# A change to a kernel

A Trainium2 kernel in raw Bass. Each change is traced through the code before it is run; then its result is given, and at the end why.

## The inputs

From the reference program:

~~~python
D_MODEL = 1024
BATCH = 1
SEQ = 512
DEPTH = 1
D_MIX = D_MODEL
ATTN_HEAD_DIM = 64
ATTN_HEADS = (D_MIX // 2) // ATTN_HEAD_DIM
ATTN_KV_HEADS = 2
ATTN_WIDTH = ATTN_HEADS * ATTN_HEAD_DIM
ATTN_KV_WIDTH = ATTN_KV_HEADS * ATTN_HEAD_DIM
WINDOW = 128
BLOCK = 128
ROPE_THETA = 10000.0
GLA_HEADS = 4
GLA_WIDTH = D_MIX - ATTN_WIDTH
GLA_DV = GLA_WIDTH // GLA_HEADS
GLA_DK = GLA_DV // 2
GLA_QK_WIDTH = GLA_HEADS * GLA_DK
GLA_GATE_RANK = 16
GLA_GATE_TAU = 16.0
GLA_CHUNK = 64
D_FF = 2816
PLE_DIM = 256
EPS = 1e-6
IN_SIZES = (ATTN_WIDTH, ATTN_KV_WIDTH, ATTN_KV_WIDTH,
            GLA_QK_WIDTH, GLA_QK_WIDTH, GLA_WIDTH, GLA_GATE_RANK, GLA_WIDTH)
D_IN = sum(IN_SIZES)
DEPTH_2 = 2
CHUNK = 64
Q_BLOCK = 128
ROPE_THETA_2 = 500000.0
ROPE_FRACTION = 4
NORM_EPS = 1e-6
N_MIXERS = 2
DIFF_HEAD_DIM = 64
DIFF_HEADS = D_MODEL // (2 * DIFF_HEAD_DIM)
DIFF_V_DIM = 2 * DIFF_HEAD_DIM
DSA_HEAD_DIM = 64
DSA_HEADS = D_MODEL // DSA_HEAD_DIM
DSA_Q_RANK = D_MODEL // 4
def setup_inputs(seed=0):
    out = dict(first_inputs(seed))
    for name, value in second_inputs(seed + 1).items():
        if name != "x":
            out[name + "_2"] = value
    return out
def setup_inputs(seed=0):
    import zlib
    import numpy as np
    out = dict(_drawn_inputs(seed))
    spreads = {}
    factors = {'q_norm': 7.131,
     'k_norm': 6.378,
     'attn_sinks': 7.237,
     'gla_b_gate': 2.745,
     'ple_gate_norm': 4.716,
     'norm_mix_2': 2.681,
     'norm_mlp_2': 2.733,
     'diff_q_norm_2': 5.074,
     'diff_k_norm_2': 5.011,
     'diff_lam_k1_2': 6.801,
     'diff_subln_2': 4.07,
     'dsa_cq_norm_2': 7.723,
     'dsa_q_norm_2': 8.0,
     'dsa_k_norm_2': 8.0}
    for name, (base, spread) in spreads.items():
        noise = np.random.default_rng([zlib.crc32(name.encode()), seed]).standard_normal(out[name].shape)
        drawn = base * np.exp(spread * noise) if base else spread * noise
        out[name] = __import__('jax').numpy.asarray(drawn.astype(out[name].dtype))
    for name, factor in factors.items():
        out[name] = (out[name] * factor).astype(out[name].dtype)
    return out
~~~

## The kernel

This version passes the check below. Parts that the changes do not touch are left out, as marked.

~~~python
from contextlib import ExitStack
import math
import numpy as np
import concourse.bass as bass
from concourse import mybir
F32 = mybir.dt.float32
F32R = mybir.dt.float32r
BF16 = mybir.dt.bfloat16
I32 = mybir.dt.int32
U8 = mybir.dt.uint8
ALU = mybir.AluOpType
ACT = mybir.ActivationFunctionType
AX = mybir.AxisListType
P = 128
D = 1024
S = 512
KT = D // P
NT = S // P
BC = 256
EPS = 1e-6
BIG = 1e30
# ... lines 22 to 38 left out
def constants():
# ... lines 40 to 42 left out
    sel = np.zeros((P, 3, 46), np.float32)
# ... lines 44 to 65 left out
    first = np.where(kj < P, -BIG, band).astype(np.float32)
# ... lines 67 to 78 left out
    at, n = {}, 0
# ... lines 80 to 97 left out
def program(nc, io, out):
    at = plan()
    NB = at["end"]
    ctx = ExitStack()
    with ctx:
# ... lines 103 to 105 left out
        def sem(name):
            if name not in sems:
                sems[name] = ctx.enter_context(nc.semaphore(name))
            return sems[name]
# ... lines 110 to 116 left out
        KB = KT * S * 4
# ... lines 118 to 125 left out
        xg2_hi, xg2_lo, h2_hi, h2_lo, free_x2, free_h2 = h_hi, h_lo, xg_hi, xg_lo, free_h, free_x
# ... lines 127 to 129 left out
        rstd_tok = sb("rstd_tok", [P, NT])
        buf_a = sb("buf_a", [P, 2, S])
        buf_b = sb("buf_b", [P, 2, S])
        buf_c = sb("buf_c", [P, 2, S])
# ... lines 134 to 136 left out
        sq = alias("sq", [P, 2, S], F32, 4 * KB + 2 * S * 4)
        rs_hi = alias("rs_hi", [P, S], F32R, 4 * KB + S * 4)
        rs_part = nc.alloc_sbuf_tensor_at("rs_part", [P, 2, P], F32R, offset=buf_d_at)
        rs_sq = sb("rs_sq", [P, P])
# ... lines 141 to 148 left out
        gcol = sb("gcol", [P, 8])
        ident = sb("ident", [P, P])
        ident_bf = sb("ident_bf", [P, P], BF16)
        sel = sb("sel", [P, 3, 46])
# ... lines 153 to 157 left out
        eps = sb("eps", [P, 1])
        one = sb("one", [P, 1])
        sm = sb("sm", [P, 96])
        sums3 = sb("sums3", [P, 2, 8])
        recip3 = sb("recip3", [P, 2, 8])
        rs_q = sb("rs_q", [P, NT, 2 * KT])
# ... lines 164 to 176 stand in the diff
        PACK = {"dq": 0, "dk": 2, "qi": 4, "kx": 5, "sq": 6, "sk": 8}
        def packed(r):
            return sem(f"rope_in{r % 2}"), 32 * (r // 2 + 1) - (16 if r % 2 and r >= PACK["kx"] else 0)
        def turned_back(r):
# ... lines 181 to 194 left out
        def hi(e, c, j=0):
            if c >= NB:
                return
            e.wait_ge(sem(f"landed{c % 2}"), 16 * j + 16 * (c // 2 + 1))
            if c >= 2:
                e.wait_ge(sem("pe_blk"), 2 * j + (c - 1))
            n = used(c)
            e.activation(w_hi[:, c % 2, 0:n], w_raw[:, c % 2, 0:n], ACT.Copy).then_inc(sem("hi_done"), 1)
        def lo(e, c, j=0):
            if c >= NB:
                return
            e.wait_ge(sem("hi_done"), 2 * j + (c + 1))
            n = used(c)
            e.tensor_tensor(w_lo[:, c % 2, 0:n], w_raw[:, c % 2, 0:n], w_hi[:, c % 2, 0:n].bitcast(F32),
                            ALU.subtract).then_inc(sem("lo_done"), 1)
        def two(c, m):
            return bank[2 * (c % 2) + m]
# ... lines 212 to 221 left out
        gq = arena[:, 3584:4608].rearrange("p (k t) -> p k t", t=S)
# ... lines 223 to 230 left out
        v2 = arena[:, 4096:8192].rearrange("p (n f) -> p n f", n=NT)
        q2 = free_h2[:, 0:KT, :]
# ... lines 233 to 235 left out
        cq = free_h2[:, 0:2, :]
        kw = free_h2[:, 2, :]
        index_score = [None, free_h2[:, 13, :], free_h2[:, 12, :], free_h2[:, 14:16, 256:512]]
        p0 = [b[:, :, :] for b in (buf_c, buf_d)]
# ... lines 240 to 272 left out
        GN = {
            "gq": dict(tiles=[(aq[:, t, :], t, t, gcol[:, 0:1]) for t in range(4)] + [(ak, 4, 4, gains[:, G_KN:G_KN + 1])],
                       pairs=[aq[:, 0:2, :], aq[:, 2:4, :], ak.unsqueeze(1)], sel=0),
            "dq": dict(tiles=[(q2[:, t, :], q2[:, t, :], t, gcol[:, 1:2]) for t in range(KT)], sel=0,
                       pairs=[q2[:, 2 * i:2 * i + 2, :] for i in range(4)]),
            "dk": dict(tiles=[(k2[:, t, :], k2[:, t, :], t, gains[:, G_DK:G_DK + 1]) for t in range(KT)], sel=0,
                       pairs=[k2[:, 2 * i:2 * i + 2, :] for i in range(4)]),
            "kx": dict(tiles=[(kw, ki, 0, None)], pairs=[kw.unsqueeze(1)], sel=0),
            "sk": dict(tiles=[(k2[:, t, :], k2[:, t, :], t, gains[:, G_SK:G_SK + 1]) for t in range(KT)], sel=0,
                       pairs=[k2[:, 2 * i:2 * i + 2, :] for i in range(4)]),
            "sq": dict(tiles=[(None, None, t, None) for t in range(KT)], sel=0,
# ... lines 284 to 297 stand in the diff
            return bank[6 + i % 2]
        def xg(p):
            return (xg_hi, xg_lo) if p < 4 else (xg2_hi, xg2_lo)
        def hidden(p):
            return (h_hi, h_lo) if p < 4 else (h2_hi, h2_lo)
# ... lines 303 to 307 left out
        def _(sp):
# ... lines 309 to 319 left out
            def row(r, src):
# ... lines 321 to 378 left out
                    sp.wait_ge(sem("pe_blk"), at["mix"])
# ... lines 380 to 391 left out
            sp.wait_ge(sem("pe_blk"), at["wout1"] + 1)
# ... lines 393 to 447 left out
            sp.wait_ge(sem("evac"), c + 4)
# ... lines 449 to 490 left out
        def _(pe):
            def mm(out, lhsT, rhs, start=True, stop=True):
                return pe.matmul(out, lhsT, rhs, start=start, stop=stop)
            def mm3(out, w, a, first, last):
                mm(out, w[0], a[0], first, False)
                mm(out, w[0], a[1], False, False)
                return mm(out, w[1], a[0], False, last)
            def begin(c, j=0):
                wait_lo(pe, c, j)
                if c >= 2 or not isinstance(j, int):
                    pe.wait_ge(sem("evac"), 2 * j + (c - 1))
            def wtile(c, k, m, width=P):
                at0 = k * BC + m * P
                return w_hi[:, c % 2, at0:at0 + width], w_lo[:, c % 2, at0:at0 + width]
            def blk(c, j=0, a=(xg_hi, xg_lo), nk=KT, ms=(0, 1), waits={}, after=None):
                begin(c, j)
                for k in range(nk):
                    for s_, v in waits.get(k, ()):
                        pe.wait_ge(s_, v)
                    for m in ms:
                        last = mm3(two(c, m), wtile(c, k, m), (a[0][:, k, :], a[1][:, k, :]), k == 0, k == nk - 1)
                    if k == nk - 1:
                        last.then_inc(sem("pe_blk"), 1)
                    if after:
                        after(k)
            def tok_part(c, m, width, per_bank, after=None, a=(xg_hi, xg_lo), mid=None):
                for t in range(NT):
                    dst = two(c, m + t // per_bank)[:, (t % per_bank) * width:(t % per_bank + 1) * width]
                    ts = slice(t * P, (t + 1) * P)
# ... lines 520 to 524 left out
                        last.then_inc(sem("pe_blk"), 1)
                    if after:
                        after(t)
            def tok_blk(c, after=None, a=(xg_hi, xg_lo), mid=None):
                begin(c)
                tok_part(c, 0, BC, 2, after, a, mid)
# ... lines 531 to 540 left out
            def ffn(name, groups, p, gated, between=None, before_down=None, last_down=None):
                for g, tiles in enumerate(groups):
# ... lines 543 to 556 left out
                    waits = {0: [(sem("h_done"), h0 + tiles // 2 - 1)], tiles - 2: [(sem("h_done"), h0 + tiles // 2)]}
                    c = at[name, g, "down"]
                    if last_down and g == len(groups) - 1:
                        last_down(c, waits)
                        continue
                    with pe.Fori(0, 2) as j:
                        for s in range(2):
                            blk(c + s, j, hidden(p), tiles, waits=waits)
                    if between and g < 2:
                        between(g)
            def gn_stat(name, i):
                d = GN[name]
                pe.wait_ge(*((sem("q_sq"), i + 1) if name == "sq" else use(name, "_sq", i + 1)))
                if i == 0 and use(name, "_rms")[1]:
                    pe.wait_ge(*use(name, "_rms"))
                for j in range(d["pairs"][i].shape[1]):
# ... lines 573 to 579 stand in the diff
                pe.wait_ge(*use("gq", "_nrm", i + 1))
                if i >= 2:
                    pe.wait_ge(*use("gq", "_sin", i - 1))
                mm(bank[4 + i % 2], rot[:], buf_a[:, i % 2, :]).then_inc(use("gq", "_rot")[0], 1)
            def gn_step(name, i, rope=False):
                idx = GN[name]["tiles"][i][2]
                if i == 0:
                    pe.wait_ge(*use(name, "_rs", 1))
                if (name, i) == ("sk", 0):
                    pe.wait_ge(sem("dot_relu"), 24)
                before = use(name, "_nrm", i - 1)
                if before[1] > 0:
                    pe.wait_ge(*before)
                dst = spread_bank(i)
                mm(dst, spread[:, idx * P:(idx + 1) * P], rs_hi[:]).then_inc(use(name, "_bc")[0], 1)
                if rope and i >= 1:
                    rotate(i - 1)
            def rope_turn(r):
                pe.wait_ge(*packed(r))
                if r:
                    pe.wait_ge(sem("rope_sin"), r)
                mm(bank[5], rot[:], buf_a[:, r % 2, :]).then_inc(sem("rope_rot"), 1)
# ... lines 602 to 628 left out
                            last.then_inc(sem("pe_blk"), 1)
# ... lines 630 to 654 left out
            pe.wait_ge(sem("evac"), c + 4)
# ... lines 656 to 663 left out
            def a1_scores(u):
# ... lines 665 to 674 left out
                for b in range(2):
                    n = 2 * (u % 2) + b
                    for half in range(2):
                        hs = slice(HD * half, HD * half + HD)
                        keys = ak if half == kv else ak_swap
                        first = P if n == 0 else 0
# ... lines 681 to 710 left out
            pe.wait_ge(sem("evac"), c + 10)
# ... lines 712 to 787 left out
            def wout(name, p, waits, first=0):
                for i in range(first, 4):
                    blk(at[name] + i, a=hidden(p), waits=waits if i == 0 else {})
# ... lines 791 to 806 left out
            last.then_inc(sem("pe_blk"), 1)
            wout1_half(1, range(4, KT)).then_inc(sem("pe_blk"), 1)
# ... lines 809 to 853 left out
            def diff_k3(k):
                if k == 6:
                    rope_turn(1)
                if k == 7:
                    gn_stat("dk", 2)
            blk(c, a=xg(4), waits=xg_waits(4))
            stats(4)
            blk(c + 1, a=xg(4))
            for i in range(1, 4):
                blk(c + 1 + i, a=xg(4), after=diff_q_stats(i))
            blk(c + 5, a=xg(4), after=diff_k1)
            blk(c + 6, a=xg(4), after=diff_k2)
            blk(c + 7, a=xg(4), after=diff_k3)
# ... lines 867 to 877 stand in the diff
                    if u >= 2:
                        pe.wait_ge(*use(name, "_exp", u - 1))
                    if dsa:
                        if g == 0:
                            pe.wait_ge(sem("kmask_done"), n)
                        if u < 2:
                            pe.wait_ge(sem("evac"), c + 11 + u)
                    elif u in (0, 16):
                        pe.wait_ge(*turned_back(PACK["dk"] + u // 16))
                    for cc in range(2):
                        hs = slice(HD * cc, HD * cc + HD)
                        mm(score_bank(u, cc)[:, 0:w], q2[hs, g, n * P:(n + 1) * P], k2[hs, g, 0:w], True, False)
                    for cc in range(2):
                        dst = score_bank(u, cc)
                        if dsa:
                            last = mm(dst[:, 0:w], ident_bf[:], kmask[:, n - 1, 0:w], False, True)
                        else:
                            last = mm(dst[:, n * P:w], ident_bf[:], chunk_mask, False, True)
                    last.then_inc(use(name, "_s")[0], 1)
# ... lines 897 to 915 left out
                def values(u):
# ... lines 917 to 922 left out
                    elif u % NT == 0 and u >= 2 * NT:
                        pe.wait_ge(*use(name, "_oc", u // NT - 1))
# ... lines 925 to 933 left out
                def spread_sums(q):
# ... lines 935 to 939 left out
                    for i in range(8):
                        cc = i % 2
                        last = mm(bank[7][HD * cc:HD * cc + HD, i // 2 * P:(i // 2 + 1) * P],
                                  recip3[:, q % 2, i:i + 1].to_broadcast([P, HD]), ident[:])
                    last.then_inc(sem("a3_spread"), 1)
# ... lines 945 to 952 stand in the diff
                for u in range(len(units)):
                    if u + 2 < len(units):
                        scores(u + 2)
                    transposes(u)
                    if dsa and u % NT == 3:
# ... lines 958 to 974 stand in the diff
                for hh in heads:
                    u = 8 * (n - 1) + hh
                    if u == 0:
                        pe.wait_ge(*turned_back(PACK["qi"]))
                        pe.wait_ge(*turned_back(PACK["kx"]))
# ... lines 980 to 983 left out
                    mm(bank[6 + u % 2][:, 0:(n + 1) * P], qi[hs, hh // 2, n * P:(n + 1) * P],
                       ki[hs, 0:(n + 1) * P]).then_inc(sem("dots"), 1)
            def up(c, n_tiles, width, after=None):
                begin(c)
                pe.wait_ge(*use("cq", "_out", 2))
                for t in range(n_tiles):
# ... lines 990 to 995 left out
                    last.then_inc(sem("up_mm") if t < n_tiles - 1 else sem("pe_blk"), 1)
# ... lines 997 to 999 left out
                pe.wait_ge(sem("evac"), c + 3)
# ... lines 1001 to 1058 left out
                pe.wait_ge(sem("evac"), c + 10 + 2 * h)
# ... lines 1060 to 1100 left out
            pe.wait_ge(sem("evac"), c + 12)
            pairs_attention("a3", True)
            wout("wout3", 7, {4 * i: [use("a3", "_oc", 5 + i)] for i in range(2)})
            def last_blocks(c, waits):
# ... lines 1105 to 1117 left out
                        pe.wait_ge(sem("evac"), c + 2)
# ... lines 1119 to 1128 left out
                for t in range(NT):
                    dst = last_bank(c + 3, t)[:, 0:BC]
                    ts = slice(t * P, (t + 1) * P)
# ... lines 1132 to 1137 left out
                                pe.wait_ge(sem("evac"), c + 3)
# ... lines 1139 to 1147 left out
        def _(act):
            def a(out_, in_, f, **kw):
                return act.activation(out_, in_, f, **kw)
# ... lines 1151 to 1162 left out
            def ffn(name, groups, p, gated, p_next, between=None, before_down=None):
                stats(p)
                for g, tiles in enumerate(groups):
# ... lines 1166 to 1170 left out
                        act.wait_ge(sem("evac"), 2 * j + (c + 1))
# ... lines 1172 to 1177 left out
                    def square_pair(j, first=False):
                        if first:
                            hi(act, c + 2, j)
                        for s_ in range(2):
                            act.wait_ge(sem("hmul"), 2 * j + (h0 + s_ + 1))
                            a(hidden(p)[0][:, bass.ds(4 * j + 2 * s_, 2), :], buf_d[:], ACT.Copy).then_inc(sem("h_hi_done"), 1)
# ... lines 1184 to 1195 left out
                    for i in range(4):
                        if g == len(groups) - 1 and p_next is not None:
                            act.wait_ge(sem("evac"), c + i + 1)
                            fin(p_next, 2 * i)
                            fin(p_next, 2 * i + 1)
                        hi(act, c + 2 + i)
                    if between and g < 2:
                        between(g)
            def sqrt_table():
# ... lines 1205 to 1218 stand in the diff
                    a(dst[:, o, :], scaled(name, i), ACT.Copy).then_inc(use(name, "_hi")[0], 1)
            def tables(k):
                act.wait_ge(sem("angles"), k + 1)
                a(sin_t[:], sin_t[:], ACT.Sin)
                a(cos_t[:], cos_t[:], ACT.Sin).then_inc(sem("tables"), 1)
            def setup(g):
# ... lines 1225 to 1227 left out
                a(sm[:, 74:76], bank[6][:, 0:2], ACT.Exp).then_inc(sem("lam_exp"), 1)
# ... lines 1229 to 1241 left out
            def a1_exp(u):
                so = 16 * (u % 2)
# ... lines 1244 to 1246 left out
                for i in range(4):
                    a(a1_p(u)[:, i // 2, (i % 2) * 256:(i % 2 + 1) * 256],
                      bank[a1_bank(u) + i // 2][:, (i % 2) * 256:(i % 2 + 1) * 256], ACT.Exp,
                      bias=sm[:, so + 4 + i:so + 5 + i], accum_out=sm[:, so + 8 + i:so + 9 + i])
# ... lines 1251 to 1261 left out
                    act.wait_ge(sem("evac"), c + i + 1)
# ... lines 1263 to 1306 left out
            for hp in range(2):
                act.wait_ge(sem("gla_x"), hp + 1)
                a(cross_of[:, hp, :, 0:4 * P], psum[:, 4 + 2 * hp:6 + 2 * hp, :], ACT.Copy).then_inc(sem("gla_xc"), 1)
            act.wait_ge(sem("gla_x"), 3)
            a(cross_of[:, :, :, 4 * P:6 * P].rearrange("p m h x -> p h m x"),
              psum[:, 2:4, :].rearrange("p h (m x) -> p h m x", m=2), ACT.Copy).then_inc(sem("gla_xc"), 1)
            act.wait_ge(sem("evac"), at["mix"] + 10)
            for m in range(2):
                a(gog[:, 2 * m:2 * m + 2, :], gog[:, 2 * m:2 * m + 2, :], ACT.Silu).then_inc(sem("gog_silu"), 1)
            sqrt_table()
            for i in range(2):
                act.wait_ge(sem("gla_pv"), 2 * i + 2)
                act.wait_ge(sem("gla_oc"), 2 * i + 1)
                gn_square("gla", i)
            gn_rms("gla")
            gn_split("gla", h_hi)
# ... lines 1323 to 1332 stand in the diff
                a(p_hi[:], psum[:, 6:8, :], ACT.Copy).then_inc(sem("p_hi"), 1)
            def embed(g):
                if g == 0:
                    c = at["proj"]
                    act.wait_ge(sem("ssq_done"), 21)
                    for t in range(KT):
                        if t < KT - 1:
                            act.wait_ge(sem("proj_mm"), t + 1)
                        else:
                            act.wait_ge(sem("pe_blk"), c + 1)
                        if t >= 2:
                            act.wait_ge(sem("emb_ssq"), max(1, t - 2))
                        a(sq[:, t % 2, :], emb_bank(t), ACT.Square).then_inc(sem("emb_sq"), 1)
                        done = sem("emb_copied") if t < KT - 1 else sem("evac")
                        a(emb[:, t, :], emb_bank(t), ACT.Copy).then_inc(done, 1)
                    hi(act, c + 2)
                else:
                    act.wait_ge(sem("emb_ms"), 1)
                    a(emb_rms, bank[5], ACT.Sqrt, bias=eps[:]).then_inc(sem("emb_rms"), 1)
                    tables(1)
            ffn("ffn2", GROUPS1, 2, True, 3, between=embed, before_down=p_split)
            stats(3)
            c = at["gate"]
            for i in range(4):
                act.wait_ge(sem("evac"), c + i + 1)
                a(sig[:, 2 * i:2 * i + 2, :], buf_a[:], ACT.Sigmoid).then_inc(sem("sig"), 1)
                hi(act, c + 2 + i)
                for t in (2 * i, 2 * i + 1):
                    act.wait_ge(sem("ple_x"), t + 1)
# ... lines 1362 to 1374 stand in the diff
                    w, so = (units[u][1] + 1) * P, 8 * (u % 4)
                    act.wait_ge(*use(name, "_m", u + 1))
                    if u >= 3:
# ... lines 1378 to 1384 stand in the diff
                                 sm[:, so + 2 + cc:so + 3 + cc])
                    last.then_inc(use(name, "_exp")[0], 1)
                def ptc(u):
# ... lines 1388 to 1391 left out
                    if dsa:
                        last = a(free_x2[:, 8 + 2 * (u % 2):10 + 2 * (u % 2), 0:w], psum[:, 4:6, 0:w], ACT.Copy)
                    else:
                        last = a(free_x2[:, 8 + 2 * (u % 2), 0:w], bank[4 + u % 2][:, 0:w], ACT.Copy)
                    last.then_inc(use(name, "_ptc")[0], 1)
                def out_tile(g):
                    if dsa:
                        act.wait_ge(sem("a3_raw"), g + 1)
                        n, g0 = 1 + g // 2, 4 * (g % 2)
                        a(h2_hi[:, g0:g0 + 4, n * P:(n + 1) * P], buf_c[:, g % 2, :].rearrange("p (a q) -> p a q", q=P),
                          ACT.Copy).then_inc(use(name, "_hi")[0], 1)
                    else:
                        act.wait_ge(*use(name, "_pv", 4 * (g + 1)))
# ... lines 1405 to 1412 stand in the diff
                    if u + 2 < len(units):
                        exp(u + 2)
                    if u % NT == 1 and u > NT:
                        out_tile(u // NT - 1)
                    if dsa and u % NT == 3:
                        act.wait_ge(sem("a3_spread"), u // NT + 1)
# ... lines 1419 to 1431 stand in the diff
            c = at["dsa"]
            stats(6)
            def relus(n, heads=range(8)):
                for hh in heads:
# ... lines 1436 to 1439 left out
                    a(buf_c[:, u % 2, 0:w], bank[6 + u % 2][:, 0:w], ACT.Relu).then_inc(sem("dot_relu"), 1)
            def up_copies(b, n, dst, done=0, between=None):
                for t in range(n):
                    if t < n - 1:
                        act.wait_ge(sem("up_mm"), done + t + 1)
                    else:
                        act.wait_ge(sem("pe_blk"), b + 1)
                    a(dst[:, t, :], pair_bank(b, t), ACT.Copy).then_inc(sem("up_copied") if t < n - 1 else sem("evac"), 1)
                    if between:
                        between(t)
            def v_copies(b, f0):
                act.wait_ge(sem("pe_blk"), b + 1)
                for t in range(NT):
                    last = a(v2[:, t, f0:f0 + BC], two(b, t // 2)[:, (t % 2) * BC:(t % 2 + 1) * BC], ACT.Copy,
                             scale=rstd_tok[:, t:t + 1])
                last.then_inc(sem("evac"), 1)
            hi(act, c + 2)
            act.wait_ge(sem("evac"), c + 1)
# ... lines 1458 to 1462 left out
            act.wait_ge(sem("evac"), c + 3)
# ... lines 1464 to 1468 left out
            act.wait_ge(sem("evac"), c + 5)
# ... lines 1470 to 1472 left out
            act.wait_ge(sem("evac"), c + 6)
# ... lines 1474 to 1480 left out
                    act.wait_ge(sem("pe_blk"), c + 8)
# ... lines 1482 to 1489 left out
                    act.wait_ge(sem("evac"), c + 7)
# ... lines 1491 to 1495 left out
            def first_exp(h):
                act.wait_ge(sem("n0_m"), h + 1)
                for cc in range(2):
                    for g in range(4):
                        i, part = 4 * cc + g, slice(g * P, (g + 1) * P)
                        head = 2 * (4 * h + g) + cc
                        last = a(p0[h][:, cc, part], bank0(h)[:, cc, part], ACT.Exp, scale=rs_q[:, 0, head:head + 1],
                                 bias=sm0[:, 3 * h, i:i + 1], accum_out=sm0[:, 3 * h + 1, i:i + 1])
# ... lines 1504 to 1536 left out
        def _(dve):
# ... lines 1538 to 1546 left out
            def ts(o, x, s1, s2, op0, op1=None):
                if op1 is None:
                    return dve.tensor_scalar(o, x, s1, None, op0)
                return dve.tensor_scalar(o, x, s1, s2, op0, op1)
# ... lines 1551 to 1559 left out
            def evac_scaled(c, dst, j=0, ms=(0, 1)):
                dve.wait_ge(sem("pe_blk"), 2 * j + (c + 1))
                for m in ms:
                    last = tt(dst[:, m, :], two(c, m), rstd[:], ALU.mult)
                last.then_inc(sem("evac"), 1)
            def evac_tok(c, dst, f0):
                dve.wait_ge(sem("pe_blk"), c + 1)
                for t in range(NT):
                    last = ts(dst[:, t, f0:f0 + BC], two(c, t // 2)[:, (t % 2) * BC:(t % 2 + 1) * BC],
                              rstd_tok[:, t:t + 1], None, ALU.mult)
                last.then_inc(sem("evac"), 1)
            def residual(c, i, scale, p_next):
                if c + i == NB - 1:
                    return
                dve.wait_ge(sem("pe_blk"), c + i + 1)
                for m in range(2):
# ... lines 1576 to 1585 stand in the diff
                stats(p)
                for g, tiles in enumerate(groups):
                    c, h0, s0 = at[name, g, "up"], hcount[0], scount[0]
                    hcount[0] += tiles // 2
                    def gated_pair(j, first=False):
                        evac_scaled(c, buf_a, j)
                        lo(dve, c + 2, j)
                        evac_scaled(c + 1, buf_b, j)
                        dve.wait_ge(sem("evac"), 2 * j + (c + 2))
                        dve.wait_ge(sem("silu"), j + (s0 + 1))
                        tt(buf_d[:], buf_b[:], buf_c[:], ALU.mult).then_inc(sem("hmul"), 1)
# ... lines 1597 to 1600 left out
                    def square_pair(j, first=False):
                        if first:
                            lo(dve, c + 2, j)
                        for s_ in range(2):
                            evac_scaled(c + s_, buf_b, j)
                            dve.wait_ge(sem("evac"), 2 * j + (c + s_ + 1))
# ... lines 1607 to 1639 left out
            def gn_scale(name, i):
                z, o, idx, g = GN[name]["tiles"][i]
# ... lines 1642 to 1655 left out
                tiles = GN["gq"]["tiles"]
# ... lines 1657 to 1662 left out
            def rope(r):
                dve.wait_ge(sem("rope_rot"), r + 1)
                if r >= 2:
                    dve.wait_ge(*turned_back(r - 2))
                tt(buf_b[:, r % 2, :], bank[5], sin_t[:], ALU.mult).then_inc(sem("rope_sin"), 1)
                dve.wait_ge(sem("rope_sin"), r + 1)
                dve.wait_ge(sem("rope_cos"), r + 1)
                tt(buf_b[:, r % 2, :], buf_b[:, r % 2, :], buf_a[:, r % 2, :], ALU.add).then_inc(sem("rope_sum"), 1)
            def gn_split(name, dhi, dlo, rsqrt=True):
                if rsqrt:
                    gn_rsqrt(name)
                tiles = GN[name]["tiles"]
                gn_scale(name, 0)
                for i, (z, o, idx, g) in enumerate(tiles):
                    if i >= 3 and i + 1 < len(tiles):
                        dve.wait_ge(*use(name, "_out", i - 2))
                    if i + 1 < len(tiles):
                        gn_scale(name, i + 1)
                    dve.wait_ge(*use(name, "_hi", i + 1))
                    tt(dlo[:, o, :], scaled(name, i), dhi[:, o, :].bitcast(F32), ALU.subtract).then_inc(use(name, "_out")[0], 1)
# ... lines 1683 to 1747 left out
            dve.wait_ge(sem("pe_blk"), c + 3)
# ... lines 1749 to 1751 left out
            last.then_inc(sem("evac"), 1)
            lo(dve, c + 4)
            dve.wait_ge(sem("pe_blk"), c + 4)
            tt(glr, two(c + 3, 0)[0:16, :], rstd[0:16, :], ALU.mult).then_inc(sem("evac"), 1)
# ... lines 1756 to 1821 left out
            def a1_max(h):
                so = 16 * (h % 2)
# ... lines 1824 to 1831 left out
            def a1_norm(h):
                so = 16 * (h % 2)
# ... lines 1834 to 1928 left out
            for i in range(4):
                evac_scaled(c + i, q2[:, 2 * i:2 * i + 2, :])
                lo(dve, c + 2 + i)
            gn_rsqrt("dq")
            dve.wait_ge(sem("tables"), 2)
            for i in range(4):
                evac_scaled(c + 4 + i, k2[:, 2 * i:2 * i + 2, :])
                lo(dve, c + 6 + i)
                for t in (range(4), range(4, 8), (), ())[i]:
                    gn_scale("dq", t)
# ... lines 1939 to 1956 stand in the diff
                        link(ins)
                        ins = tt(sm[:, so:so + 2], sm[:, so:so + 2], rs_q[:, n, 2 * g:2 * g + 2], ALU.mult)
                    ins.then_inc(use(name, "_m")[0], 1)
                def norm(u):
# ... lines 1961 to 1967 stand in the diff
                    if u >= 2:
                        dve.wait_ge(*use(name, "_t", u - 1))
                    stt(d, p1, sm[:, so + 5:so + 6], p0, ALU.mult, ALU.add).then_inc(use(name, "_prob")[0], 1)
# ... lines 1971 to 1973 left out
                def divide(q):
                    dve.wait_ge(*use(name, "_pv", NT * q + 4))
                    dve.wait_ge(sem("a3_rows"), q + 1)
                    if q >= 2:
                        dve.wait_ge(*use(name, "_oc", q - 1))
                    tt(buf_c[:, q % 2, :], bank[6], buf_d[:, q % 2, :], ALU.mult).then_inc(sem("a3_raw"), 1)
                def out_tile(g):
                    dve.wait_ge(*use(name, "_hi", g + 1))
                    n, g0 = 1 + g // 2, 4 * (g % 2)
                    part = slice(n * P, (n + 1) * P)
                    tt(h2_lo[:, g0:g0 + 4, part], buf_c[:, g % 2, :].rearrange("p (a q) -> p a q", q=P),
                       h2_hi[:, g0:g0 + 4, part].bitcast(F32), ALU.subtract).then_inc(use(name, "_oc")[0], 1)
                if early:
# ... lines 1987 to 1996 stand in the diff
                    if dsa and u % NT == 2:
                        recips(u // NT)
                    if dsa and u % NT == 0 and u:
                        divide(u // NT - 1)
                    if dsa and u % NT == 1 and u > NT:
                        out_tile(u // NT - 1)
                    if between:
                        between(u)
# ... lines 2005 to 2011 stand in the diff
            ffn("mlp0", GROUPS2, 5, False, 1.0, 6)
            c = at["dsa"]
            stats(6)
# ... lines 2015 to 2017 left out
            def score_row(n):
                row = index_score[n]
                return (row, row[:, 1, P:2 * P]) if n == 3 else (row[:, 0:(n + 1) * P], row[:, n * P:(n + 1) * P])
            def index_sum(n, between=None):
                w = (n + 1) * P
                sc, last = score_row(n)
                for hh in range(8):
                    u = 8 * (n - 1) + hh
                    dve.wait_ge(sem("dot_relu"), u + 1)
                    if hh == 0:
                        ts(sc, halves(n, buf_c[:, u % 2, 0:w]), widx[:, n, 0:1], None, ALU.mult).then_inc(sem("dot_acc"), 1)
                    else:
                        dve.wait_ge(sem("dot_acc"), u)
                        stt(sc, halves(n, buf_c[:, u % 2, 0:w]), widx[:, n, hh:hh + 1], sc, ALU.mult, ALU.add).then_inc(sem("dot_acc"), 1)
# ... lines 2032 to 2180 left out
                    pool.tensor_tensor(buf_c[:, i % 2, :], buf_a[:, i % 2, :], cos_t[:], ALU.mult).then_inc(use("gq", "_cos")[0], 1)
# ... lines 2182 to 2200 left out
            pool.wait_ge(sem("pe_blk"), at["mix"] + 10)
# ... lines 2202 to 2246 left out
~~~

## The check

Each version is built for the chip and then run in the instruction-level simulator with its race detector on. The run must end, and the outputs must be finite and agree with the reference within bounds. A version can fail by a data race, a semaphore race, a deadlock, NaN or inf, wrong values, a read of memory that it has not written, or a refusal by the build. The simulator fills memory that was never written with NaN and refuses most reads of bytes that still belong to an earlier tile.

## Change 1, to the kernel above

~~~diff
--- before.py
+++ after.py
@@ -164,13 +164,13 @@
         sm0 = sb("sm0", [P, 6, 8])
         psum = ctx.enter_context(nc.psum_tensor("psum", [P, 8, S], F32))
         bank = [psum[:, i, :] for i in range(8)]
-        TILES = {"gq": 5, "gla": 4, "dq": 8, "dk": 8, "sub": 8, "cq": 2, "kx": 1, "sk": 8, "sq": 8}
+        TILES = {"gq": 5, "gla": 4, "dq": 8, "dk": 8, "sua": 4, "sub": 4, "cq": 2, "kx": 1, "sk": 8, "sq": 8}
         def use(name, kind, v=0):
             if name in ("a2", "a3"):
                 per = {"_oc": KT, "_hi": 0}.get(kind, KT * NT)
                 return sem("pairs" + kind), v + (per if name == "a3" else 0)
-            users = {"_hi": ("gla", "sub", "cq"), "_rot": ("gq",), "_sin": ("gq",), "_cos": ("gq",),
-                     "_out": ("gq", "gla", "sub", "cq")}.get(kind, tuple(TILES))
+            users = {"_hi": ("gla", "sua", "sub", "cq"), "_rot": ("gq",), "_sin": ("gq",), "_cos": ("gq",),
+                     "_out": ("gq", "gla", "sua", "sub", "cq")}.get(kind, tuple(TILES))
             each = {"_rms": lambda n: 1, "_rs": lambda n: 1, "_sq": lambda n: (TILES[n] + 1) // 2,
                     "_msq": lambda n: (TILES[n] + 1) // 2}.get(kind, TILES.get)
             return sem("norm" + kind), v + sum(each(n) for n in users[:users.index(name)])
@@ -284,14 +284,18 @@
                        pairs=[sq_sq[:, 2 * i:2 * i + 2, :] for i in range(4)]),
             "gla": dict(tiles=[(gla_o[:, t, :], 4 + t, t, None) for t in range(4)], sel=1,
                         pairs=[psum[:, 4 + 2 * i:6 + 2 * i, :] for i in range(2)]),
-            "sub": dict(tiles=[(q2[:, t, :], t, t, gcol[:, 3:4]) for t in range(KT)], sel=1,
-                        pairs=[q2[:, 2 * i:2 * i + 2, :] for i in range(4)]),
+            "sua": dict(tiles=[(q2[:, t, :], t, t, gcol[:, 3:4]) for t in range(4)], sel=1,
+                        pairs=[q2[:, 2 * i:2 * i + 2, :] for i in range(2)]),
+            "sub": dict(tiles=[(q2[:, 4 + t, :], 4 + t, t, gcol[:, 3:4]) for t in range(4)], sel=1,
+                        pairs=[q2[:, 4 + 2 * i:6 + 2 * i, :] for i in range(2)]),
             "cq": dict(tiles=[(cq[:, t, :], t, 0, gains[:, G_CQ + t:G_CQ + t + 1]) for t in range(2)], sel=2, pairs=[cq]),
         }
         def squares(name, i):
             if name == "sq":
                 return GN[name]["pairs"][i]
-            return (buf_a, buf_b, buf_c, sq)[i] if name == "sub" else sq
+            return {"sua": (buf_a, buf_b), "sub": (buf_c, sq)}.get(name, (sq,) * 4)[i]
+        def stat_rows(name):
+            return bank[5][:, 2 * P:3 * P] if name == "sua" else bank[4][:, 0:P]
         def scaled(name, i):
             return (buf_a, buf_b)[0 if name == "gq" else i // 2 % 2][:, i % 2, :]
         def spread_bank(i):
@@ -573,7 +577,7 @@
                     idx = d["tiles"][2 * i + j][2]
                     first, final = 2 * i + j == 0, 2 * i + j == len(d["tiles"]) - 1
                     for n in range(NT):
-                        last = mm(bank[4][32 * n:32 * n + 32, 0:P], sel[:, d["sel"], 14 - 2 * idx:46 - 2 * idx],
+                        last = mm(stat_rows(name)[32 * n:32 * n + 32, :], sel[:, d["sel"], 14 - 2 * idx:46 - 2 * idx],
                                   squares(name, i)[:, j, n * P:(n + 1) * P], first, final)
                 last.then_inc(use(name, "_msq")[0], 1)
             def rotate(i):
@@ -867,11 +871,10 @@
             tok_blk(c + 8, after=lambda t: gn_stat("dk", 3) if t == 1 else None, a=xg(4))
             tok_blk(c + 9, after=lambda t: gn_step("dk", t), a=xg(4))
             tok_blk(c + 10, after=lambda t: gn_step("dk", 4 + t), mid=lambda t: rope_turn(2) if t == 3 else None, a=xg(4))
-            tok_blk(c + 11, mid=lambda t: rope_turn(3) if t == 3 else None, a=xg(4))
             def pairs_attention(name, dsa, early=False):
                 units = MASK_UNITS if dsa else PAIR_UNITS
                 def score_bank(u, cc):
-                    return bank[2 * ((u + dsa) % 2) + cc]
+                    return bank[2 * ((u + 1) % 2) + cc]
                 def scores(u):
                     g, n = units[u]
                     w = (n + 1) * P
@@ -945,8 +948,6 @@
                 if early:
                     scores(0)
                     return
-                if not dsa:
-                    scores(0)
                 scores(1)
                 if dsa:
                     first_values(1)
@@ -958,17 +959,52 @@
                         spread_sums(u // NT)
                     if u >= 1:
                         values(u - 1)
+                    if not dsa and u == 20:
+                        gn_stat("sua", 0)
+                        gn_stat("sua", 1)
                 values(len(units) - 1)
+            def first_pair(t):
+                if t == 2:
+                    pe.wait_ge(sem("evac"), c + 11)
+                    pairs_attention("a2", False, early=True)
+            tok_blk(c + 11, mid=lambda t: rope_turn(3) if t == 3 else None, a=xg(4), after=first_pair)
             pe.wait_ge(sem("evac"), c + 12)
+            pe.wait_ge(sem("v_half"), 1)
             pe.wait_ge(sem("rope_sin"), 4)
             pairs_attention("a2", False)
-            for i in range(4):
-                gn_stat("sub", i)
-            for i in range(3):
-                gn_step("sub", i)
-            blk(at["wout2"], a=hidden(5), waits={k: [use("sub", "_out", k + 1)] for k in range(KT)},
-                after=lambda k: gn_step("sub", k + 3) if k + 3 < KT else None)
-            wout("wout2", 5, {}, first=1)
+            def wout2_half(i, ks):
+                w = at["wout2"] + i
+                for k in ks:
+                    for m in range(2):
+                        last = mm3(two(w, m), wtile(w, k, m), (h2_hi[:, k, :], h2_lo[:, k, :]), k == 0, k == KT - 1)
+                return last
+            gn_stat("sub", 0)
+            pe.wait_ge(*use("a2", "_oc", 7))
+            gn_step("sua", 0)
+            gn_stat("sub", 1)
+            gn_step("sua", 1)
+            gn_step("sua", 2)
+            begin(at["wout2"])
+            for k in range(4):
+                pe.wait_ge(*use("sua", "_out", k + 1))
+                wout2_half(0, (k,))
+                if k == 0:
+                    gn_step("sua", 3)
+            begin(at["wout2"] + 1)
+            wout2_half(1, (0, 1))
+            gn_step("sub", 0)
+            wout2_half(1, (2,))
+            gn_step("sub", 1)
+            wout2_half(1, (3,))
+            gn_step("sub", 2)
+            for k in range(4, KT):
+                pe.wait_ge(*use("sub", "_out", k - 3))
+                last = wout2_half(0, (k,))
+                if k == 4:
+                    gn_step("sub", 3)
+            last.then_inc(sem("pe_blk"), 1)
+            wout2_half(1, range(4, KT)).then_inc(sem("pe_blk"), 1)
+            wout("wout2", 5, {}, first=2)
             ffn("mlp0", GROUPS2, 5, False)
             c = at["dsa"]
             def dots(n, heads):
@@ -1205,14 +1241,14 @@
                 a(sm[:, 70:71], eps[:], ACT.Sqrt)
             def gn_square(name, i):
                 src = GN[name]["pairs"][i]
-                if name != "sub" and use(name, "_msq", i)[1]:
+                if name not in ("sua", "sub") and use(name, "_msq", i)[1]:
                     act.wait_ge(*use(name, "_msq", i))
                 a(squares(name, i)[:, 0:src.shape[1], :], src, ACT.Square).then_inc(use(name, "_sq")[0], 1)
             def gn_rms(name):
                 act.wait_ge(*use(name, "_msq", len(GN[name]["pairs"])))
                 if use(name, "_rs")[1]:
                     act.wait_ge(*use(name, "_rs"))
-                a(rs_sq[:], bank[4][:, 0:P], ACT.Sqrt, bias=eps[:]).then_inc(use(name, "_rms")[0], 1)
+                a(rs_sq[:], stat_rows(name), ACT.Sqrt, bias=eps[:]).then_inc(use(name, "_rms")[0], 1)
             def gn_split(name, dst):
                 for i, (z, o, idx, g) in enumerate(GN[name]["tiles"]):
                     act.wait_ge(*use(name, "_nrm", i + 1))
@@ -1323,10 +1359,13 @@
             def wout(name, p):
                 c = at[name]
                 for i in range(4):
+                    if name == "wout2" and i == 0:
+                        hi(act, c + 2)
                     act.wait_ge(sem("evac"), c + i + 1)
                     fin(p, 2 * i)
                     fin(p, 2 * i + 1)
-                    hi(act, c + 2 + i)
+                    if name != "wout2" or i:
+                        hi(act, c + 2 + i)
             wout("wout1", 2)
             def p_split():
                 act.wait_ge(sem("p_tr"), 2)
@@ -1362,13 +1401,19 @@
                     fin(4, t)
             c = at["diff"]
             stats(4)
-            for i in range(12):
+            for i in range(11):
                 hi(act, c + 2 + i)
                 if i < 8:
                     act.wait_ge(sem("evac"), c + i + 1)
                     gn_square("dk" if i >= 4 else "dq", i % 4)
                 if i in (3, 7):
                     gn_rms("dk" if i == 7 else "dq")
+            def v_last():
+                act.wait_ge(sem("pe_blk"), c + 12)
+                for t in (2, 3):
+                    last = a(v2[:, t, 3 * BC:4 * BC], two(c + 11, 1)[:, (t % 2) * BC:(t % 2 + 1) * BC], ACT.Copy,
+                             scale=rstd_tok[:, t:t + 1])
+                last.then_inc(sem("v_half"), 1)
             def pairs_attention(name, dsa):
                 units = MASK_UNITS if dsa else PAIR_UNITS
                 def exp(u):
@@ -1378,7 +1423,8 @@
                         act.wait_ge(*use(name, "_t", u - 2))
                     for cc in range(2):
                         g, n = units[u]
-                        last = a(free_x2[:, 2 * (u % 3) + cc, 0:w], bank[2 * ((u + dsa) % 2) + cc][:, 0:w], ACT.Exp,
+                        row = free_h2[:, 8 + cc, 0:w] if not dsa and u == 0 else free_x2[:, 2 * (u % 3) + cc, 0:w]
+                        last = a(row, bank[2 * ((u + 1) % 2) + cc][:, 0:w], ACT.Exp,
                                  scale=rs_q[:, n, 2 * g + cc:2 * g + cc + 1] if dsa else 1.0,
                                  bias=sm[:, so + cc:so + cc + 1],
                                  accum_out=sums3[:, u // NT % 2, 2 * (u % NT) + cc:2 * (u % NT) + cc + 1] if dsa else
@@ -1405,8 +1451,10 @@
                         a(q2[:, g, :], bank[6 + g % 2], ACT.Copy).then_inc(use(name, "_oc")[0], 1)
                         if g % 2:
                             act.wait_ge(*use(name, "_oc", g + 1))
-                            gn_square("sub", g // 2)
+                            gn_square(("sua", "sub")[g // 4], g // 2 % 2)
                 exp(0)
+                if not dsa:
+                    v_last()
                 exp(1)
                 for u, (g, n) in enumerate(units):
                     ptc(u)
@@ -1419,13 +1467,15 @@
                         a(buf_d[:, u // NT % 2, :], bank[7], ACT.Copy).then_inc(sem("a3_rows"), 1)
                     if dsa and u == 0:
                         first_out(1)
-                    if dsa and u == 6:
-                        hi(act, at["dsa"] + 13)
-                if not dsa:
-                    sqrt_table()
+                    if u == 6:
+                        hi(act, at["dsa" if dsa else "diff"] + 13)
+                    if not dsa and u == 30:
+                        sqrt_table()
+                        gn_rms("sua")
                 out_tile(len(units) // NT - 1)
             pairs_attention("a2", False)
             gn_rms("sub")
+            gn_split("sua", h2_hi)
             gn_split("sub", h2_hi)
             wout("wout2", 5)
             ffn("mlp0", GROUPS2, 5, False, 6)
@@ -1576,10 +1626,14 @@
                     t = 2 * i + m
                     last = stt(x_res[:, t, :], two(c + i, m), scale, x_res[:, t, :], ALU.mult, ALU.add)
                 last.then_inc(sem("evac"), 1)
+                split_first = c + i == at["wout2"]
+                if split_first:
+                    lo(dve, c + 2)
                 if p_next is not None:
                     fin(p_next, 2 * i)
                     fin(p_next, 2 * i + 1)
-                lo(dve, c + 2 + i)
+                if not split_first:
+                    lo(dve, c + 2 + i)
             hcount, scount = [0], [0]
             def ffn(name, groups, p, gated, scale, p_next, between=None, before_down=None):
                 hid_hi, hid_lo = hidden(p)
@@ -1939,18 +1993,23 @@
                 if i in (1, 2):
                     rope(i - 1)
             gn_rsqrt("dk")
-            for i in range(4):
+            for i in range(3):
                 evac_tok(c + 8 + i, v2, i * BC)
                 lo(dve, c + 10 + i)
-                for t in (range(4), range(4, 8), (), ())[i]:
+                for t in (range(4), range(4, 8), ())[i]:
                     gn_scale("dk", t)
-                if i in (1, 2):
-                    rope(1 + i)
+                if i == 1:
+                    rope(2)
+            def v_last():
+                dve.wait_ge(sem("pe_blk"), c + 12)
+                for t in (0, 1):
+                    last = ts(v2[:, t, 3 * BC:4 * BC], two(c + 11, 0)[:, t * BC:(t + 1) * BC], rstd_tok[:, t:t + 1], None, ALU.mult)
+                last.then_inc(sem("evac"), 1)
             def pairs_attention(name, dsa, between=None, early=False):
                 units = MASK_UNITS if dsa else PAIR_UNITS
                 def smax(u):
                     g, n = units[u]
-                    w, so, b = (n + 1) * P, 8 * (u % 4), 2 * ((u + dsa) % 2)
+                    w, so, b = (n + 1) * P, 8 * (u % 4), 2 * ((u + 1) % 2)
                     dve.wait_ge(*use(name, "_s", u + 1))
                     ins = dve.tensor_reduce(sm[:, so:so + 2], psum[:, b:b + 2, 0:w], AX.X, ALU.max, negate=True)
                     if dsa:
@@ -1961,7 +2020,7 @@
                     w, so = (units[u][1] + 1) * P, 8 * (u % 4)
                     dve.wait_ge(*use(name, "_exp", u + 1))
                     link(dve.reciprocal(sm[:, so + 4:so + 6], sm[:, so + 2:so + 4]))
-                    p0, p1 = (free_x2[:, 2 * (u % 3) + cc, 0:w] for cc in range(2))
+                    p0, p1 = (free_x2[:, 2 * (u % 3) + cc, 0:w] if u else free_h2[:, 8 + cc, 0:w] for cc in range(2))
                     d = free_x2[:, 6 + u % 2, 0:w]
                     ts(p0, p0, sm[:, so + 4:so + 5], None, ALU.mult)
                     link(tt(sm[:, so + 5:so + 6], sm[:, so + 5:so + 6], gcol[:, 4:5], ALU.mult))
@@ -1987,10 +2046,10 @@
                     smax(0)
                     return
                 if not dsa:
-                    smax(0)
+                    norm(0)
                 smax(1)
                 for u, (g, n) in enumerate(units):
-                    if not dsa:
+                    if not dsa and u:
                         norm(u)
                     if u + 2 < len(units):
                         smax(u + 2)
@@ -2005,7 +2064,11 @@
                 if dsa:
                     divide(len(units) // NT - 1)
                     out_tile(len(units) // NT - 1)
-            pairs_attention("a2", False)
+            pairs_attention("a2", False, early=True)
+            rope(3)
+            v_last()
+            pairs_attention("a2", False, between=lambda u: lo(dve, c + 13) if u == 6 else None)
+            gn_split("sua", h2_hi, h2_lo)
             gn_split("sub", h2_hi, h2_lo)
             for i in range(4):
                 residual(at["wout2"], i, 1.0, 5)
~~~

### Trace

1. The diff, hunk by hunk.
- `TILES` and `use`: "sub" (8 tiles) becomes "sua" 4 plus "sub" 4, which moves the counts of `norm_*`.
- `GN`, `squares`, `stat_rows`: sua squares go to buf_a and buf_b, sub squares to buf_c and sq. Sua statistics go to `bank[5][:, 2 * P:3 * P]`.
- `gn_stat` and `gn_rms` use `stat_rows`.
- PE: `score_bank` parity is (u+1)%2. scores(0) runs inside `tok_blk(c + 11)`. The sua statistics run at u == 20. wout2 halves are interleaved by hand.
- ACT: hi(c+13) moves to u == 6. `v_last` adds `v_half`. exp(0) goes to `free_h2[:, 8 + cc]`. `gn_rms("sua")` runs at u == 30.
- DVE: early smax(0), then rope(3), `v_last`, norm(0) first, lo(c+13) at u == 6, two gn_splits, and an earlier lo in `residual`.

2. Counts. `_sq` and `_msq` give 2 + 2 = 4, as before. `_nrm`, `_bc`, `_hi` and `_out` give 4 + 4 = 8. `_rms` and `_rs` each gain one user and one producer. Later names, cq onward, shift by that one. The counts agree.

3. Do early scores collide with block c+11? `two(c, m)` is `bank[2 * (c % 2) + m]`. In dsa, scores(0) on banks 2,3 waits for evac c+11, so block dsa+10 owns banks 2,3 and dsa is odd. The diff stage has 12 blocks, wout2 has 4, and the ffn blocks come in pairs, so diff is odd as well. Block c+10 is in banks 2,3 and c+11 in 0,1. scores(0) uses 2,3 after `pe.wait_ge(sem("evac"), c + 11)`. scores(1) uses 0,1 after evac c+12 and `v_half` 1. This closes.

4. Can the early part deadlock? scores(0) waits for turned_back(2). That needs rope(2), which DVE runs at i == 1, and rope_turn(2), which PE ran in c+10. DVE smax(0) then waits for `_s` 1 from t == 2. rope(3) waits for rope_turn(3), which PE reaches at t == 3 and which needs only rope_sin 3 and packed(3). v_last on both engines waits for pe_blk c+12. No printed cycle appears. The SP order is left out.

5. Is exp(0)'s row memory free? `free_x2` is `free_h`, the area of xg2, which c+11 still reads. The row therefore goes to `free_h2[:, 8 + cc]`, in the xg_lo area. norm(0) reads the same name, `if u else free_h2[:, 8 + cc, 0:w]`. Its output `free_x2[:, 6, 0:w]` is written after DVE v_last has waited for pe_blk c+12. ACT's exp(1) also follows v_last. Later h2_lo writes come long after norm(0). This closes.

6. v_last. DVE reads bank `two(c+11, 0)` and ACT reads `two(c+11, 1)`, two different banks. They write v2 rows 0,1 and 2,3. Both increments are awaited by PE before values. This closes.

7. Weights. ACT splits up to c+12 with `range(11)`, and DVE splits up to c+12 at i = 2. c+13 follows at u == 6 on both. ACT waits there for `_t` 7 and `_m` 9; DVE gives `_m` 9 in smax(8), before `between`. In wout2, ACT hi(w+2) waits for pe_blk w+1, which PE gives after k = 7 of half 0. DVE lo(w+2) follows its evac increment. No cycle.

8. Sua squares. ACT out_tile runs at u = 5, 9, 13, 17 for g = 0..3, so squares come at u = 9 (buf_a) and 17 (buf_b). PE waits for turned_back(3) in scores(16), which precedes exp(17) and then the buf_b square. buf_a's rope readers finished before the DVE chain went on. PE reads both squares at u == 20.

9. Is bank 5 free at PE u == 20? values(19) has just consumed ptc(19), so ACT has left bank 5. Both statistics run back to back with start only on the first matmul of each quadrant. The write is ordered.

10. What happens to those columns between u = 20 and ACT's u == 30? `ptc` reads `bank[4 + u % 2][:, 0:w]` with w = (n+1)·128, so odd units transpose into bank 5: 21, 23, ..., 31. Columns 256:384 survive only if every odd unit has n ≤ 1. If n ran 0,1,2,3, unit 23 would have w = 512 and cover them. The definition of PAIR_UNITS is left out, so byte survival cannot be settled.

11. Is the read ordered against PE's next use of bank 5? ACT at u = 30 does ptc(30), then `gn_rms("sua")`, reading `bank[5][:, 256:384]`. PE at u = 31 calls transposes(31) into bank 5 before `values(u - 1)` = values(30). Its data needs `_prob` 32, from norm(31), from exp(31), which ACT issued at u = 29. Reusing bank 5 needs only ptc(29). values(30) needs ptc(30), but comes after transposes(31). The `_rms` wait sits in `gn_stat("sub", 0)`, after values(31). No printed wait makes transposes(31) follow the Sqrt read. The transposes body is left out, but neither its data nor its bank reuse needs anything after ptc(30). The Trainium skill's PSUM page says TensorE writing while ScalarE touches the same bank × quadrant raises PSUM_COLLISION, even at disjoint columns, and both accesses span all partitions. If unit 31 is 512 wide, the bytes overlap too.

12. Tail of the stage. gn_stat("sub", 0) uses bank 4 after values(31), hence after ptc(30). gn_step("sua", 0) writes bank 6 after `_oc` 7. gn_step("sua", 1) writes bank 7 after the sub square 2, which follows `_oc` 8. ACT gn_rms("sub") waits for sua `_rs` and for `_msq`; PE gives the second after gn_step("sua", 0), which DVE alone unblocks. No cycle.

13. wout2 halves. Half 0 is in banks 2,3 and half 1 in 0,1, each with start at k = 0 and stop at k = 7, and pe_blk rises in order. h2_hi tiles overlay q2 tiles of the same index only, and each is written after its scaling. rs_hi is rewritten after all four sua tiles were scaled. This closes.

14. Weighing. Counts, waits and aliases hold. The weak place is `bank[5][:, 2 * P:3 * P]`, read at ACT u == 30 while transposes(31) may write the same bank with no printed order. With wide odd units it is also a byte race and the statistics are lost. If odd units are narrow and the detector compares bytes only, the version passes. The forecast is a race on PSUM bank 5, with real doubt because the unit order is not printed.

Verdict before the run: it fails with a data race (chance of passing: 45 in 100).

### Result

The version failed with a data race.

~~~text
PsumBankConflict: PSUM bank conflict (core 0): PE WRITE(psum) and the earlier Activation READ(psum) both use PSUM bank 5, partitions 0-31, and nothing orders them: the earlier instruction is Activation instruction #468 and engine PE is only synchronized with Activation instructions through #464.
Prior Instruction I-11018 : ACT Activation wait:S[norm_rs]>=4 out=[dt.float32@rs_sq_set:[[128, 128], [1, 128]]] in=[dt.float32@psum_set+2816:[[4096, 128], [1, 128]], dt.float32@eps_set:[[1, 128], [1, 1]], 1, 0] func=ActivationFunctionType.Sqrt  update:S[norm_rms]++1
Current Instruction I-5682 :  PE Matmult wait:S[pairs_ptc]>=30 out=[dt.float32@psum_set+2560:[[4096, 128], [1, 128]]] in=[dt.float32@ident_set:[[128, 128], [1, 128]], dt.float32@free_h_54_set+3584:[[8192, 128], [1, 128]]] start_tensor_calc=True stop_tensor_calc=True is_transpose=True tile_size=(128, 128) tile_position=(0, 0)  update:S[pairs_t]++1
~~~

## Trying a fix

Step 11 found this fault. The Prior I-11018 is the Sqrt of `gn_rms("sua")`, reading bank 5 at psum+2816. The Current I-5682 belongs to `transposes(31)`, writing bank 5 at psum+2560. Its wait `pairs_ptc` >= 30 covers ACT only through #464, while the Sqrt is #468.

~~~diff
--- before.py
+++ after.py
@@ -955,4 +955,6 @@
                     if u + 2 < len(units):
                         scores(u + 2)
+                    if not dsa and u == 31:
+                        pe.wait_ge(*use("sua", "_rms", 1))
                     transposes(u)
                     if dsa and u % NT == 3:
~~~

The wait puts the first write of `transposes(31)` after the Sqrt. It cannot close a cycle on printed lines: ACT reaches `gn_rms("sua")` after `ptc(30)`, whose transposes PE has already issued, and the statistics come at u == 20. The count equals the one that `gn_stat("sub", 0)` awaits. The remaining risk is that wide odd units overwrite columns 256:384, or that the stopped run hid a later fault. Passing is likelier than not. Chance of passing: 77 in 100.

The patched version passed the check.

The pass confirms that the new wait orders the Sqrt before `transposes(31)` and closes no cycle; the patched version was not run on a chip. The patch cures the fault with the one order that was missing. It gives up the freedom of `transposes(31)` to run ahead of the Sqrt, and PE's work behind it waits too. One sentence of the try is wrong: the wait `pairs_ptc` >= 30 by itself reaches only `ptc(29)`. The #464 of the message is how far PE is synchronized with ACT by everything it has waited for, and the data of `transposes(31)` comes from `norm(31)`, which waits for `exp(31)`, issued after `ptc(29)`.

## Why change 1 failed

The deciding rule is in the message and in the Trainium skill's PSUM page: different engines in one bank and quadrant must be ordered, whatever the columns. Before the change the "sub" statistics were written and read after the unit loop, so no transposes came between.

A run on the chip could go wrong: if the two overlap in time, the page gives PSUM_COLLISION, status 1004 and mostly wrong data for the reader. Not run on a chip.

The trace in hindsight. The forecast of a data race was right, and step 11 decided it.

Steps 9, 10 and 11 rest partly on left-out bodies of values, transposes and ptc, and on `PAIR_UNITS`. The result settles the wait in transposes(31), and that the checker compares bank and partitions, not bytes alone.

Step 10's doubt was whether columns 256:384 survive. The patched version reads them before transposes(31) and passes, so the odd units 21 to 29 are likely at most 256 columns wide. Its pass says nothing of unit 31's width. No second fault was named.

To carry over. When a result is parked in unused columns of a PSUM bank that another engine's loop still writes, order its read against the next write to that bank and quadrant, not just to its columns. Count which loop trip the writer's wait really covers.
